# A change to a kernel

A Trainium2 kernel in Tile. Each change is traced through the code before it is run; then its result is given, and at the end why.

## The inputs

From the reference program:

~~~python
D_MODEL = 1024
BATCH = 1
SEQ = 512
DEPTH = 1
CHUNK = 64
Q_BLOCK = 128
DA_HEADS = 4
DA_HEAD_DIM = 64
DA_WIDTH = DA_HEADS * 2 * DA_HEAD_DIM
SB_HEADS = 8
SB_HEAD_DIM = 64
SB_WIDTH = SB_HEADS * SB_HEAD_DIM
MIX_WIDTH = DA_WIDTH + SB_WIDTH
IN_WIDTH = 3 * DA_WIDTH + 3 * SB_WIDTH
REL_BUCKETS = 32
REL_MAX_DIST = 128
N_GROUPS = 4
EXPERTS_PER_GROUP = 8
N_EXPERTS = N_GROUPS * EXPERTS_PER_GROUP
TOP_K = 2
EXPERT_HIDDEN = 512
MOE_BLOCK = 256
EPS = 1e-6
kernel_name = "hymba_diff_stickbreak_hmoe_block"
_drawn_inputs = setup_inputs
def setup_inputs(seed: int = 0) -> dict:
    key = jax.random.key(seed)
    ks = jax.random.split(key, 24)
    f32 = jnp.float32
    nrm = lambda k, shape, s: jax.random.normal(k, shape, f32) * s
    gain = lambda k, shape: 1.0 + 0.02 * jax.random.normal(k, shape, f32)
    return {
        "x": jax.random.normal(ks[0], (BATCH, SEQ, D_MODEL), f32),
        "g_attn": gain(ks[1], (DEPTH, D_MODEL)),
        "w_in": nrm(ks[2], (DEPTH, D_MODEL, IN_WIDTH), D_MODEL ** -0.5),
        "qn_g": gain(ks[3], (DEPTH, DA_HEAD_DIM)),
        "kn_g": gain(ks[4], (DEPTH, DA_HEAD_DIM)),
        "lam_q1": nrm(ks[5], (DEPTH, DA_HEAD_DIM), 0.1),
        "lam_k1": nrm(ks[6], (DEPTH, DA_HEAD_DIM), 0.1),
        "lam_q2": nrm(ks[7], (DEPTH, DA_HEAD_DIM), 0.1),
        "lam_k2": nrm(ks[8], (DEPTH, DA_HEAD_DIM), 0.1),
        "subln_g": gain(ks[9], (DEPTH, 2 * DA_HEAD_DIM)),
        "sb_out_g": gain(ks[10], (DEPTH, SB_HEAD_DIM)),
        "rel_bias": nrm(ks[11], (REL_BUCKETS, DA_HEADS), 0.5),
        "w_o": nrm(ks[12], (DEPTH, MIX_WIDTH, D_MODEL), MIX_WIDTH ** -0.5),
        "g_ffn": gain(ks[13], (DEPTH, D_MODEL)),
        "w_router_g": nrm(ks[14], (DEPTH, D_MODEL, N_GROUPS), D_MODEL ** -0.5),
        "b_router_g": nrm(ks[15], (DEPTH, N_GROUPS), 0.01),
        "w_router_e": nrm(ks[16], (DEPTH, D_MODEL, N_EXPERTS), D_MODEL ** -0.5),
        "b_router_e": nrm(ks[17], (DEPTH, N_EXPERTS), 0.01),
        "w1": nrm(ks[18], (DEPTH, N_EXPERTS, D_MODEL, EXPERT_HIDDEN), D_MODEL ** -0.5),
        "w3": nrm(ks[19], (DEPTH, N_EXPERTS, D_MODEL, EXPERT_HIDDEN), D_MODEL ** -0.5),
        "w2": nrm(ks[20], (DEPTH, N_EXPERTS, EXPERT_HIDDEN, D_MODEL), EXPERT_HIDDEN ** -0.5),
    }
def setup_inputs(seed=0):
    import zlib
    import numpy as np
    out = dict(_drawn_inputs(seed))
    spreads = {}
    factors = {'qn_g': 2.784,
     'kn_g': 3.315,
     'lam_q1': 64.0,
     'subln_g': 10.544,
     'sb_out_g': 8.513,
     'b_router_g': 64.0,
     'b_router_e': 29.975,
     'g_ffn': 5.13}
    for name, (base, spread) in spreads.items():
        noise = np.random.default_rng([zlib.crc32(name.encode()), seed]).standard_normal(out[name].shape)
        drawn = base * np.exp(spread * noise) if base else spread * noise
        out[name] = __import__('jax').numpy.asarray(drawn.astype(out[name].dtype))
    for name, factor in factors.items():
        out[name] = (out[name] * factor).astype(out[name].dtype)
    return out
~~~

## The kernel

This version passes the check below. Parts that the changes do not touch are left out, as marked.

~~~python
from contextlib import ExitStack
import numpy as np
import concourse.bass as bass
import concourse.tile as tile
from concourse import mybir
from concourse._compat import with_exitstack
F32 = mybir.dt.float32
F32R = mybir.dt.float32r
BF16 = mybir.dt.bfloat16
I32 = mybir.dt.int32
U32 = mybir.dt.uint32
AF = mybir.ActivationFunctionType
ALU = mybir.AluOpType
AX = mybir.AxisListType
PSUM = bass.MemoryType.PSUM
DRAM = bass.MemoryType.DRAM
P = 128
SEQ = 512
D = 1024
NT = SEQ // P
KC = D // P
NE = 32
HID = 512
# ... lines 24 to 30 stand in the diff
    def add(self, gen):
        self.gens.append(gen)
    def later(self, n, fn):
        self.due.append((self.tick + n, fn))
# ... lines 35 to 39 left out
    def step(self):
        self.tick += 1
        now = sorted((d for d in self.due if d[0] <= self.tick), key=lambda d: d[0])
        self.due = [d for d in self.due if d[0] > self.tick]
        for _, fn in now:
            fn()
        while self.gens:
            try:
                next(self.gens[0])
                return True
            except StopIteration:
                self.gens.pop(0)
        return False
    def fill(self, n):
        for _ in range(n):
            self.step()
    def flush(self):
        while self.due:
            now, self.due = sorted(self.due, key=lambda d: d[0]), []
            for _, fn in now:
                fn()
@with_exitstack
def tile_block(ctx: ExitStack, tc: tile.TileContext, a: dict, out: bass.AP):
    nc = tc.nc
    const = ctx.enter_context(tc.tile_pool(name="const", bufs=1, side="left"))
    dram = ctx.enter_context(tc.tile_pool(name="dram", bufs=1, space=DRAM))
    psum = ctx.enter_context(tc.tile_pool(name="psum", bufs=2, space=PSUM))
# ... lines 67 to 72 stand in the diff
    mixh = pool_mx.tile([P, NT, KC, P], F32R, name="mixh")
    mixl = pool_mx.tile([P, NT, KC, P], F32R, name="mixl")
    pool_mx.seal()
    pool_ht = tc.alloc_tile_pool(name="ht", bufs=1, side="right", reuse_waits="tile")
    ctx.enter_context(tc.manual_schedule())
    wv = Weave()
    x_in = a["x"][0].rearrange("(t p) d -> t p d", p=P)
# ... lines 80 to 86 stand in the diff
        x_t += [xt2[:, 0], xt2[:, 1]]
    g_tile = quad("kl", F32).rearrange("p a b c -> p a (b c)")
    g_all = g_tile[:, 0]
    r_tile = quad("kl", F32).rearrange("p a b c -> p a (b c)")
    oh_rel, vneg = r_tile[0:32, 0, 0:640], r_tile[0:4, 1, 0:640]
    COLS = {}
    for j in range(2):
# ... lines 94 to 129 stand in the diff
    ones_f = const.tile([P, P], F32, name="ones_f")
    nc.vector.memset(ones_f, 1.0)
    nc.gpsimd.affine_select(ident, ones_f, pattern=[[1, P]], compare_op=ALU.is_equal, fill=0.0,
                            base=0, channel_multiplier=-1)
    neg_half = const.tile([P, 8], F32, name="neg_half")
    nc.gpsimd.memset(neg_half, -0.5)
    def rstd_of(dst, ss, n, w):
        nc.vector.tensor_scalar(ss, ss, 1.0 / n, EPS, op0=ALU.mult, op1=ALU.add)
        nc.gpsimd.tensor_tensor(dst, ss, neg_half[:, :w], op=ALU.pow)
    hTh = pool_ht.tile([P, NT, KC, P], F32R, name="hTh")
    hTl = pool_ht.tile([P, NT, KC, P], F32R, name="hTl")
    sqs = [quad("kh", F32).rearrange("p a b c -> p a (b c)") for _ in range(2)]
    sqs = [sqs[t // 2][:, t % 2] for t in range(NT)]
    rs0 = const.tile([P, NT], F32, name="rs0")
    def square(t):
        ss = const.tile([P, 1], F32, tag="ss1", name="ss1", bufs=2)
        nc.scalar.activation(sqs[t], x_t[t], AF.Square, accum_out=ss)
        rstd_of(rs0[:, t:t + 1], ss, D, 1)
    def scale(t):
        for h in range(2):
            cs = slice(h * 512, h * 512 + 512)
            nc.vector.scalar_tensor_tensor(sqs[t][:, cs], x_t[t][:, cs], rs0[:, t:t + 1], g_all[:, cs],
                                           op0=ALU.mult, op1=ALU.mult)
    def turn_x(t, *between):
        for h in range(2):
            pb = bank("tr")
            for k in range(4):
                c = (4 * h + k) * P
                nc.tensor.transpose(pb[:, k * P:(k + 1) * P], sqs[t][:, c:c + P], ident)
            ph = pb.rearrange("p (k t) -> p k t", k=4)
            dh = hTh[:, t, 4 * h:4 * h + 4]
            nc.scalar.copy(dh, ph)
            for f in between[h:h + 1]:
# ... lines 163 to 168 stand in the diff
    high[0](), high[1](), low[0]()
    scale(0)
    square(1)
    low[1]()
    turn_x(0, high[2], high[3])
# ... lines 174 to 212 stand in the diff
        for f in todo or []:
            f()
    def rows_bundles(lh, ll, w, t0, pb, order, first_k=True, last_k=True):
        wh, wl = w
        for u in range(2):
            for n, k in enumerate(order):
                st, sp = first_k and n + u == 0, last_k and n == len(order) - 1 and u == 1
                for x, y, first, last in ((ll, wh, st, False), (lh, wl, False, False), (lh, wh, False, sp)):
                    nc.tensor.matmul(pb[:, u], lhsT=x[:, t0 + u, k], rhs=y[:, k], start=first, stop=last,
                                     skip_group_check=True)
                if n % 2 == 1:
                    yield
    def cols_bundles(w, c, pb):
        wh, wl = w
        cs = slice(c * P, (c + 1) * P)
        for k in range(KC):
            nc.tensor.matmul(pb, lhsT=wl[:, k, cs], rhs=hTh[:, :, k], start=(k == 0), stop=False)
            nc.tensor.matmul(pb, lhsT=wh[:, k, cs], rhs=hTl[:, :, k], start=False, stop=False)
# ... lines 231 to 236 left out
    def put_q(qs, src, gain=None):
# ... lines 238 to 241 left out
        def low():
            for e in range(2):
                hi, lo = halves(e)
                nc.vector.scalar_tensor_tensor(qs(lo, e), src(hi), g[e], qs(hi, e).bitcast(F32), op0=ALU.mult,
                                               op1=ALU.subtract)
        wv.chain((1, low))
    def put_k(kh, kl, src, gain=None):
# ... lines 249 to 252 left out
        def low():
            for e in range(2):
                hi, lo = halves(e)
                nc.vector.scalar_tensor_tensor(kl(hi, e), src(hi), g[e], kh(hi, e).bitcast(F32), op0=ALU.mult,
                                               op1=ALU.subtract)
# ... lines 258 to 266 left out
        for t0 in (0, 2):
# ... lines 268 to 270 left out
    def make_sb(i, n, res):
# ... lines 272 to 275 left out
        for c in range(2):
            pb = bank("mm")
            yield from cols_bundles(split[i], c, pb)
            src = lambda rows, pb=pb: pb[rows]
# ... lines 280 to 284 left out
    def make_da(i, n, res):
# ... lines 286 to 289 left out
        for t0 in (0, 2):
# ... lines 291 to 302 left out
            def turn(t0=t0, sq=sq):
# ... lines 304 to 309 left out
                src = lambda rows: pt[rows]
                if n == "q":
                    put_q(lambda r, e: res["q"][r, e, :, cs], src, gqk[:, 0:1])
                else:
                    put_k(lambda r, e: res["k"][0][r, e, :, cs], lambda r, e: res["k"][1][r, e, :, cs], src,
                          gqk[:, 1:2])
            wv.chain((1, total), (4, norm), (3, turn))
    def mix_out(*parts):
        for dh, dl, pb, gain in parts:
            nc.scalar.activation(dh, pb, AF.Copy, scale=gain)
        def low():
            for dh, dl, pb, gain in parts:
                nc.vector.scalar_tensor_tensor(dl, pb, gain, dh.bitcast(F32), op0=ALU.mult, op1=ALU.subtract)
        wv.chain((1, low))
    def scores(r, c, e, i):
        n = (i + 1) * P
        kh, kl = r["k"]
        q = r["q"][:, e, c, i * P:(i + 1) * P]
        pb = bank("sc")
# ... lines 329 to 340 stand in the diff
        ss = const.tile([P, 8], F32, tag="ho", name="ho", bufs=2)[:, :groups]
        rs = const.tile([P, 8], F32, tag="hr", name="hr", bufs=2)[:, :groups]
        nc.scalar.activation(sq, src, AF.Square)
        def total():
            nc.vector.reduce_sum(ss, sq, axis=AX.X)
            rstd_of(rs, ss, width, groups)
# ... lines 347 to 360 stand in the diff
            nc.gpsimd.affine_select(nsig[:, i * P:n], nsig[:, i * P:n], pattern=[[-1, P]],
                                    compare_op=ALU.is_gt, fill=1.0, base=0, channel_multiplier=1)
            nc.gpsimd.affine_select(sig[:, i * P:n], sig[:, i * P:n], pattern=[[-1, P]],
                                    compare_op=ALU.is_gt, fill=0.0, base=0, channel_multiplier=1)
            rev = nsig[:, n::-1]
            nc.vector.tensor_tensor_scan(rev, rev, ones_f[:, 0:1].to_broadcast([P, n + 1]), 1.0,
                                         op0=ALU.mult, op1=ALU.mult)
# ... lines 368 to 374 stand in the diff
                for u in range(2):
# ... lines 376 to 382 stand in the diff
                    for t in range(NT):
                        nc.tensor.transpose(pb[:, t * P:(t + 1) * P],
                                            o[:, 2 * t:2 * t + 2].rearrange("p e d -> p (e d)"), ident)
# ... lines 386 to 400 stand in the diff
        lp = const.tile([P, 64], F32, name="lam_p")
        for i in range(2):
            nc.vector.scalar_tensor_tensor(lp, lamv[:, 2 * i], 1.0, lamv[:, 2 * i + 1], op0=ALU.mult,
                                           op1=ALU.mult, accum_out=s2[:, i:i + 1])
# ... lines 405 to 412 stand in the diff
            mn = const.tile([P, 2], F32, tag="mn", name="mn", bufs=4)
            sm = const.tile([P, 2], F32, tag="sm", name="sm", bufs=4)
            rc = const.tile([P, 2], F32, tag="rc", name="rc", bufs=4)
            cf = const.tile([P, 1], F32, tag="cf", name="cf", bufs=4)
# ... lines 417 to 423 stand in the diff
                nc.scalar.activation(e[:, :n], e[:, :n], AF.Exp, bias=mn[:, m:m + 1], scale=-1.0,
                                     accum_out=sm[:, m:m + 1])
                p.append(e)
            ps[i, h] = (p, sm, rc, cf)
        def combine(i, h):
            n = (i + 1) * P
            p, sm, rc, cf = ps[i, h]
            nc.vector.reciprocal(rc, sm)
            nc.vector.scalar_tensor_tensor(cf, sm[:, 0:1], neg_lam, rc[:, 1:2], op0=ALU.mult, op1=ALU.mult)
# ... lines 433 to 439 stand in the diff
                outs[i // 2] = pool_at.tile([P, 2, 2, P], F32, tag="on", name="on", bufs=2)
            po, o = pos[i // 2][:, h, i % 2], outs[i // 2][:, h, i % 2]
            w = ws.pop((i, h))
# ... lines 443 to 445 left out
            nc.scalar.activation(o, po, AF.Copy, scale=ps.pop((i, h))[2][:, 0:1])
            if i % 2 == 1 and h == 1:
                o4 = outs[i // 2].rearrange("p h u d -> p (h u) d")
                sq = pool.tile([P, 4, P], F32, tag="osq", name="osq", bufs=1)
                def turn():
                    pb = bank("tr", (P, 2, 2, P))
                    for hh in range(2):
                        for u in range(2):
                            nc.tensor.transpose(pb[:, hh, u], o4[:, 2 * hh + u], ident)
                    ts_ = slice(i - 1, i + 1)
# ... lines 456 to 534 stand in the diff
    def load_parts(p):
        keys = [(n, h, e) for n in ("w1", "w3", "w2") for h in range(2) for e in range(2)]
        t = {}
        for n, h, e in keys:
            t[n, h, e] = ring_tile()
            if n != "w2":
                nc.sync.dma_start(t[n, h, e], (w1 if n == "w1" else w3)[2 * p + e, h])
            else:
                src = w2c if p == NP - 1 else w2
                nc.sync.dma_start(t[n, h, e].rearrange("p (j d) -> p j d", j=4 if p == NP - 1 else 2),
# ... lines 545 to 555 stand in the diff
    gf_bc = h2t
    gf = a["g_ffn"]
    nc.sync.dma_start(gf_bc, bass.AP(tensor=gf.tensor, offset=gf.offset, ap=[[0, P], [1, D]]))
    wr = pool_r.tile([P, KC, 36], F32, name="wr")
    rbias = pool_r.tile([P, 36], F32, name="rbias")
    raw_r = {}
    for n, c0, w in (("w_router_g", 0, 4), ("w_router_e", 4, 32)):
        raw_r[n] = pool_r.tile([P, 2, 4 * w], F32, name=f"raw_{n}")
# ... lines 564 to 597 stand in the diff
    rstd2 = pool_r.tile([P, NT], F32, name="rstd2")
    sq2 = pool_r.tile([P, 512], F32, name="sq2")
    def half_done(t, h):
        xh = xs[:, t, h * 512:(h + 1) * 512]
        nc.scalar.activation(sq2, xh, AF.Square, accum_out=ssq[:, t, h:h + 1])
        pb = bank("tr")
        xp = xh.rearrange("p (b r) -> p r b", r=4)
        for r in range(4):
            nc.tensor.transpose(pb[:, r * P:(r + 1) * P], xp[:, r], ident)
        x2T[2 * t + h] = pool_raw.tile([P, 4, P], F32, tag="w_raw", name="x2T", bufs=4)
        nc.scalar.copy(x2T[2 * t + h], pb.rearrange("p (k t) -> p k t", k=4))
    def norm_done(t):
        ss = const.tile([P, 1], F32, tag="ss1", name="ss1", bufs=2)
        nc.vector.tensor_tensor(ss, ssq[:, t, 0:1], ssq[:, t, 1:2], op=ALU.add)
        rstd_of(rstd2[:, t:t + 1], ss, D, 1)
    def logits(t):
        pl = bank("sc", (P, 36))
        for k in range(KC):
            nc.tensor.matmul(pl, lhsT=x2T[2 * t + k // 4][:, k % 4], rhs=wr[:, k], start=(k == 0), stop=(k == KC - 1))
        nc.vector.scalar_tensor_tensor(lg[:, t], pl, rstd2[:, t:t + 1], rbias, op0=ALU.mult, op1=ALU.add)
    def make_h2(t, eng):
        hs = h2t.rearrange("p (h c) -> p h c", h=2)
        for h in range(2):
            nc.vector.scalar_tensor_tensor(
                hs[:, h].rearrange("p (r b) -> p r b", r=4),
                xs[:, t, h * 512:(h + 1) * 512].rearrange("p (b r) -> p r b", r=4),
                rstd2[:, t:t + 1], gf_all[:, h], op0=ALU.mult, op1=ALU.mult)
        for h in range(2):
# ... lines 626 to 654 stand in the diff
    desc = tmp([P, 4], "desc")
    nc.gpsimd.iota(desc, pattern=[[-1, 4]], base=4, channel_multiplier=0, allow_small_or_imprecise_dtypes=True)
# ... lines 657 to 660 left out
    before = tmp([P, P], "before", BF16)
    nc.gpsimd.affine_select(before, ones_f, pattern=[[1, P]], compare_op=ALU.is_gt, fill=0.0,
# ... lines 663 to 670 left out
    nc.vector.tensor_tensor(ge, lgg, gmb, op=ALU.subtract)
# ... lines 672 to 716 left out
    def dispatch(oh, gt):
# ... lines 718 to 738 left out
        def finish():
# ... lines 740 to 749 left out
            for e in range(2):
                rows = slice(64 * e, 64 * e + 64)
# ... lines 752 to 774 left out
        pb = bank("tr", (P, 4, P))
# ... lines 776 to 781 left out
        nc.scalar.activation(yh, py, AF.Copy, scale=gsl)
        nc.vector.scalar_tensor_tensor(yl, py, gsl, yh.bitcast(F32), op0=ALU.mult, op1=ALU.subtract)
# ... lines 784 to 786 left out
        py = [bank("sc") for _ in range(2)]
# ... lines 788 to 800 left out
    def combine_half(y, oht, c, store=False):
        yh, yl = y
        for t_ in range(NT):
# ... lines 804 to 806 left out
            acc = xs[:, t_, c * 512:(c + 1) * 512]
# ... lines 808 to 818 left out
    nc.vector.scalar_tensor_tensor(den, e2[:, :, 0], 1.0, gs, op0=ALU.add, op1=ALU.mult)
    nc.vector.reciprocal(den, den)
    nc.vector.tensor_tensor(e2[:, :, 1], e2[:, :, 0], den, op=ALU.mult)
    nc.vector.tensor_tensor(a12[:, 0], a12[:, 0], den.unsqueeze(2).to_broadcast([P, NT, NE]), op=ALU.mult)
    nc.vector.tensor_tensor(a12[:, 1], a12[:, 1], e2[:, :, 1:2].to_broadcast([P, NT, NE]), op=ALU.mult)
    nc.vector.tensor_tensor(gate, a12[:, 0], a12[:, 1], op=ALU.add)
# ... lines 825 to 827 left out
    nc.vector.tensor_scalar(cint, cmax, -1.0, None, op0=ALU.add)
# ... lines 829 to 831 left out
    nc.vector.tensor_tensor(gate_hl[:, :, :, 1], gate, gate_hl[:, :, :, 0].bitcast(F32), op=ALU.subtract)
    turner = small([P, NT, P + 4], "turner", F32R)
    nc.vector.tensor_copy(turner[:, :, :P], ident.unsqueeze(1).to_broadcast([P, NT, P]))
    pool_r.release()
# ... lines 836 to 846 stand in the diff
                with tc.For_i(0, NP, 1) as iv:
                    rk, gt = wk("ork", [P, NT, 2]), wk("ogt", [P, NT, 2, 2])
                    nc.vector.tensor_copy(rk, rank[:, :, bass.ds(iv * 2, 2)])
                    nc.vector.tensor_copy(gt, gate_hl[:, :, bass.ds(iv * 2, 2)].bitcast(F32))
# ... lines 851 to 854 left out
                    def fetch(n, h, e):
                        t[n, h, e] = spare()
                        if n == "w2":
                            nc.sync.dma_start(t[n, h, e].rearrange("p (j d) -> p j d", j=2),
                                              w2[bass.ds(iv * 2 + e, 1), h].rearrange("o p j d -> p (o j) d"))
                        else:
                            src = w1 if n == "w1" else w3
                            nc.sync.dma_start(t[n, h, e],
                                              src[bass.ds(iv * 2 + e, 1), h].rearrange("o p f -> p (o f)"))
# ... lines 864 to 883 left out
    for p in range(NP):
# ... lines 885 to 898 left out
        sl = hidden(tiles, d)
        nd = None if p >= NP - 2 else pair_dispatch(p + 1)
        g = nd["gather"]() if nd else iter(())
        run(*([combine_half(prev[0], prev[1], 0)] if prev else []), (next(g) for _ in range(4 if nd else 0)))
# ... lines 903 to 906 left out
        if not last:
            prev = outputs(tiles, ht, d["gsl"]), d["oht"]
            tiles, d = nxt, nd
    yh, yl = new_y()
    for c in range(2):
        py = bank("sc")
        for j in range(4):
            for e in range(2):
                nc.tensor.matmul(py[64 * e:64 * e + 64], lhsT=ht[:, j, 64 * e:64 * e + 64],
# ... lines 916 to 925 stand in the diff
           (1, 17), (2, 18), (3, 19), (4, 20), (5, 21), (6, 22), (7, 23), (8, 24), (12, 25), (16, 26),
           (23, 27), (32, 28), (46, 29), (64, 30), (91, 31)]
def rel_onehot():
    rel = np.arange(-511, 129)
    oh = np.zeros((32, 640), np.float32)
    for i, (s, b) in enumerate(_STARTS):
# ... lines 932 to 934 left out
_INS = ['x', 'g_attn', 'w_in', 'qn_g', 'kn_g', 'lam_q1', 'lam_k1', 'lam_q2', 'lam_k2', 'subln_g',
        'sb_out_g', 'rel_bias', 'w_o', 'g_ffn', 'w_router_g', 'b_router_g', 'w_router_e', 'b_router_e',
        'w1', 'w3', 'w2']
def kernel(**inputs):
    import concourse.bacc as bacc
    from concourse.bass_utils import run_bass_kernel_spmd
# ... lines 941 to 952 left out
~~~

## The check

Each version is built for the chip and then run in the instruction-level simulator with its race detector on. The run must end, and the outputs must be finite and agree with the reference within bounds. A version can fail by a data race, a semaphore race, a deadlock, NaN or inf, wrong values, a read of memory that it has not written, or a refusal by the build. The simulator fills memory that was never written with NaN and refuses most reads of bytes that still belong to an earlier tile. Tile gives a tile its slot at its first write; tiles of one tag take their slots in the order in which the code first writes them, while other ready work may be reordered; a deadlock over slots is found when the kernel is built. The race detector takes semaphore waits and drains, with what follows from them, as order. Queue order serves between TensorE's matmuls and transposes, except in the row-tile case below; on another engine it does not order a compute instruction's write after an earlier compute instruction's read, whatever the distance. It also counts as data races, when nothing orders them, two engines on one PSUM bank and 32-partition quadrant, reads included; two matmuls from different row tiles of one tiling mode into one bank and quadrant; and two Pool instructions in which different Q7 cores both read or both write the same 16 partitions, the cores being counted from each operand's start partition. A wait on an engine's compute instruction covers its earlier compute instructions. Most reads of SBUF or PSUM bytes last written under another tensor's name are refused, padding included.

## Change 1, to the kernel above

~~~diff
--- before.py
+++ after.py
@@ -24,7 +24,6 @@
 SLOTS = 64
 EPS = 1e-6
 BIG = 1e30
-N_E1 = 12
 class Weave:
     def __init__(self):
         self.gens, self.due, self.tick = [], [], 0
@@ -67,6 +66,7 @@
     def bank(tag, shape=(P, 512), name=None):
         return psum.tile(list(shape), F32, tag=tag, name=name or f"ps_{tag}")
     pool_w8 = tc.alloc_tile_pool(name="w8", bufs=1, side="left", reuse_waits="tile")
+    pool_q8 = tc.alloc_tile_pool(name="q8", bufs=1, side="left", reuse_waits="tile")
     pool_raw = tc.alloc_tile_pool(name="raw", bufs=1, side="left", reuse_waits="tile")
     pool_at = tc.alloc_tile_pool(name="at", bufs=1, side="left", reuse_waits="tile")
     pool_mx = tc.alloc_tile_pool(name="mx", bufs=1, side="right", reuse_waits="tile")
@@ -80,7 +80,7 @@
     w_in = a["w_in"][0].rearrange("(k p) c -> p k c", p=P)
     w_o = a["w_o"][0].rearrange("(k p) c -> p k c", p=P)
     def quad(tag, dt=F32R):
-        return pool_at.tile([P, 2, 2, SEQ], dt, tag=tag, name=tag, bufs=2)
+        return pool_q8.tile([P, 2, 2, SEQ], dt, tag=tag, name=tag, bufs=2)
     x_t = []
     for _ in range(2):
         xt2 = quad("qs", F32).rearrange("p a b c -> p a (b c)")
@@ -94,36 +94,51 @@
         for i, n in enumerate(("q", "k", "v")):
             COLS["da", n, j] = 512 * i + 256 * j
             COLS["sb", n, j] = 1536 + 512 * i + 256 * j
-    ORDER = [("sb", "v", 0), ("sb", "q", 0), ("sb", "k", 0), ("sb", "q", 1), ("sb", "k", 1), ("sb", "v", 1),
-             ("da", "q", 0), ("da", "k", 0), ("da", "v", 0), ("da", "q", 1), ("da", "k", 1), ("da", "v", 1)]
-    SRC = [(w_in, COLS[c]) for c in ORDER] + [(w_o, 256 * c) for c in range(4)]
+    ORDER = [(g, n, j) for g in ("da", "sb") for j in range(2) for n in ("q", "k", "v")]
+    N_IN = len(ORDER)
+    KF = 6
+    PIECES = [(i, w_in[:, k:k + 2, COLS[c]:COLS[c] + 256], k // 2) for i, c in enumerate(ORDER)
+              for k in range(0, KC, 2)]
+    PIECES += [(N_IN + c, w_o[:, k:k + 2, 256 * c:256 * c + 256], k // 2) for c in range(4) for k in range(0, KF, 2)]
+    PIECES += [(N_IN + 4, w_o[:, KF:, 256 * c:256 * c + 256], c) for c in range(4)]
     raw, split = {}, {}
-    def load_w(i, k):
-        if i < len(SRC):
-            src, c0 = SRC[i]
-            raw[i, k] = pool_raw.tile([P, 2, 256], F32, tag="w_raw", name="w_raw", bufs=4)
-            nc.sync.dma_start(raw[i, k], src[:, k:k + 2, c0:c0 + 256])
+    def load_w():
+        if len(raw) < len(PIECES):
+            i, src, n = PIECES[len(raw)]
+            raw[i, n] = pool_raw.tile([P, 2, 256], F32, tag="w_raw", name="w_raw", bufs=4)
+            nc.sync.dma_start(raw[i, n], src)
     def split_pieces(i, eng):
-        if i >= len(SRC):
-            return []
-        wh = pool_w8.tile([P, KC, 256], F32R, tag="w_h", name="w_h", bufs=2)
-        wl = pool_w8.tile([P, KC, 256], F32R, tag="w_l", name="w_l", bufs=2)
+        wh = pool_w8.tile([P, 2048], F32R, tag="w_h", name="w_h", bufs=2)
+        wl = pool_w8.tile([P, 2048], F32R, tag="w_l", name="w_l", bufs=2)
+        if i == N_IN + 4:
+            wh, wl = (w.rearrange("p (k c) -> p k c", k=2) for w in (wh, wl))
+            part = lambda w, n: w[:, :, 256 * n:256 * n + 256]
+        else:
+            wh, wl = (w.rearrange("p (k c) -> p k c", c=256) for w in (wh, wl))
+            part = lambda w, n: w[:, 2 * n:2 * n + 2]
         split[i] = (wh, wl)
-        def high(k):
-            nc.scalar.copy(wh[:, k:k + 2], raw[i, k])
-        def low(k):
-            e = eng(k) if callable(eng) else eng
-            e.tensor_tensor(wl[:, k:k + 2], raw[i, k], wh[:, k:k + 2].bitcast(F32), op=ALU.subtract)
-            load_w(i + 1, k)
-        return [lambda f=f, k=k: f(k) for k in range(0, KC, 2) for f in (high, low)]
+        def high(n):
+            nc.scalar.copy(part(wh, n), raw[i, n])
+        def low(n):
+            eng.tensor_tensor(part(wl, n), raw[i, n], part(wh, n).bitcast(F32), op=ALU.subtract)
+            load_w()
+        return [lambda f=f, n=n: f(n) for j, _, n in PIECES if j == i for f in (high, low)]
     nc.sync.dma_start(x_t[0], x_in[0])
     ga = a["g_attn"]
     nc.scalar.dma_start(g_all, bass.AP(tensor=ga.tensor, offset=ga.offset, ap=[[0, P], [1, D]]))
-    load_w(0, 0)
-    load_w(0, 2)
+    gqk = const.tile([P, 2], F32, name="gqk")
+    gsub = const.tile([P, 1], F32, name="gsub")
+    gsb = const.tile([P, 1], F32, name="gsb")
+    col = lambda ap, n: bass.AP(tensor=ap.tensor, offset=ap.offset, ap=[[1, n], [1, 1]])
+    for m in range(2):
+        rows = slice(64 * m, 64 * m + 64)
+        nc.scalar.dma_start(gqk[rows, 0:1], col(a["qn_g"], 64))
+        nc.scalar.dma_start(gqk[rows, 1:2], col(a["kn_g"], 64))
+    load_w()
+    load_w()
     nc.sync.dma_start(x_t[1], x_in[1])
-    load_w(0, 4)
-    load_w(0, 6)
+    load_w()
+    load_w()
     for t in range(2, NT):
         nc.sync.dma_start(x_t[t], x_in[t])
     ident = const.tile([P, P], F32, name="ident")
@@ -163,6 +178,7 @@
                 f()
             nc.vector.tensor_tensor(hTl[:, t, 4 * h:4 * h + 4], ph, dh.bitcast(F32),
                                     op=ALU.subtract)
+    nc.gpsimd.tensor_scalar(gqk[:, 0:1], gqk[:, 0:1], -0.125, None, op0=ALU.mult)
     first = split_pieces(0, nc.gpsimd)
     high, low = first[0::2], first[1::2]
     square(0)
@@ -174,39 +190,31 @@
     low[2](), low[3]()
     scale(1)
     square(2)
-    gqk = const.tile([P, 2], F32, name="gqk")
-    gsub = const.tile([P, 1], F32, name="gsub")
-    gsb = const.tile([P, 1], F32, name="gsb")
     lamv = pool_at.tile([P, 4, 64], F32, name="lamv")
     rb = pool_at.tile([32, 4], F32, name="rb")
-    bt = pool_at.tile([P, 4, 512], F32, name="bt")
+    bt = pool_q8.tile([P, 4, 512], F32, tag="bt", name="bt")
     vdram = dram.tile([4, P, 640], F32, name="vdram")
-    col = lambda ap, n: bass.AP(tensor=ap.tensor, offset=ap.offset, ap=[[1, n], [1, 1]])
     def small_loads():
         nc.sync.dma_start(rb, a["rel_bias"])
         nc.sync.dma_start(oh_rel, a["rel_onehot"])
         for m in range(2):
-            rows = slice(64 * m, 64 * m + 64)
-            nc.sync.dma_start(gsb[rows], col(a["sb_out_g"], 64))
-            nc.sync.dma_start(gqk[rows, 0:1], col(a["qn_g"], 64))
-            nc.sync.dma_start(gqk[rows, 1:2], col(a["kn_g"], 64))
+            nc.sync.dma_start(gsb[64 * m:64 * m + 64], col(a["sb_out_g"], 64))
         nc.sync.dma_start(gsub, col(a["subln_g"], 128))
         for i, n in enumerate(("lam_q1", "lam_k1", "lam_q2", "lam_k2")):
             s = a[n]
             nc.sync.dma_start(lamv[:, i], bass.AP(tensor=s.tensor, offset=s.offset, ap=[[0, P], [1, 64]]))
     def bias_rows():
-        nc.vector.tensor_scalar(gqk[:, 0:1], gqk[:, 0:1], -0.125, None, op0=ALU.mult)
         nc.vector.tensor_scalar(gsub, gsub, 0.8, None, op0=ALU.mult)
         for c0, c1 in ((0, 512), (512, 640)):
             pb = bank("o")
             nc.tensor.matmul(pb[:4, :c1 - c0], lhsT=rb, rhs=oh_rel[:, c0:c1], start=True, stop=True)
             nc.scalar.mul(vneg[:, c0:c1], pb[:4, :c1 - c0], -1.0)
         nc.sync.dma_start(vdram, vneg.unsqueeze(1).to_broadcast([4, P, 640]))
-    def with_split(i, bundles, eng=None, at=(5, 6, 7, 8, 9, 10, 11, 12)):
+    def with_split(i, bundles, at=(5, 6, 7, 8, 9, 10, 11, 12)):
         todo = None
         for n, b in enumerate(bundles):
             if n == at[0]:
-                todo = split_pieces(i + 1, eng or nc.vector)
+                todo = split_pieces(i + 1, nc.vector)
             if n in at and todo:
                 todo.pop(0)()
             yield b
@@ -329,12 +337,12 @@
         nc.tensor.matmul(pb[:, :n], lhsT=q, rhs=kl[:, e, c, :n], start=True, stop=False)
         nc.tensor.matmul(pb[:, :n], lhsT=q, rhs=kh[:, e, c, :n], start=False, stop=True)
         return pb
-    def transposed(src, i, pool, tag, bufs):
+    def transposed(src, i, pool):
         n = (i + 1) * P
         pb = bank("tr")
         for j in range(i + 1):
             nc.tensor.transpose(pb[:, j * P:(j + 1) * P], src[:, j * P:(j + 1) * P], ident)
-        dst = pool.tile([P, NT, P], F32, tag=tag, name=tag, bufs=bufs)
+        dst = pool.tile([P, NT, P], F32, tag="pT", name="pT", bufs=3)
         nc.scalar.copy(dst[:, :i + 1], pb[:, :n].rearrange("p (j t) -> p j t", t=P))
         return dst
     def head_norm(o, src, sq, groups, width, after):
@@ -347,14 +355,12 @@
         def norm():
             nc.vector.tensor_tensor(o, src, rs.unsqueeze(2).to_broadcast([P, groups, width]), op=ALU.mult)
         wv.chain((1, total), (4, norm), (3, after))
-    def sb_attention(pool, j, r, per_step):
-        tasks = [(c, i, e) for c in range(2) for i in range(NT) for e in range(2)]
+    def sb_tasks(pool, j, r, rows):
         sigs, ats, pos = {}, {}, {}
         def weights(c, i, e):
             n = (i + 1) * P
             z = scores(r, c, e, i)
-            sig = pool.tile([P, SEQ], F32, tag="sig", name="sig", bufs=3)
-            nsig = pool.tile([P, SEQ + 1], F32, tag="nsig", name="nsig", bufs=3)
+            sig, nsig = (pool.tile([P, SEQ + 1], F32, tag="p", name="p", bufs=8) for _ in range(2))
             nc.scalar.activation(nsig[:, :n], z[:, :n], AF.Sigmoid, scale=-0.125)
             nc.scalar.activation(sig[:, :n], z[:, :n], AF.Sigmoid, scale=0.125)
             nc.gpsimd.memset(nsig[:, n:n + 1], 1.0)
@@ -368,7 +374,7 @@
             nc.gpsimd.tensor_tensor(sig[:, :n], sig[:, :n], nsig[:, 1:n + 1], op=ALU.mult)
             sigs[c, i, e] = sig
         def values(c, i, e):
-            if (i, e) == (0, 0):
+            if (i, e) == (rows[c][0], 0):
                 pos[c] = bank("o", (P, NT, 2, 64))
             at = ats.pop((c, i, e))
             for s in range(i + 1):
@@ -376,7 +382,7 @@
                     nc.tensor.matmul(pos[c][64 * u:64 * u + 64, i, e], lhsT=at[:, s, 64 * u:64 * u + 64],
                                      rhs=r["v"][:, s, P * c + 64 * e:P * c + 64 * e + 64], start=(s == 0),
                                      stop=(s == i))
-            if (i, e) == (NT - 1, 1):
+            if (i, e) == (rows[c][-1], 1):
                 o = pool_at.tile([P, 8, 64], F32, tag="on", name="on", bufs=2)
                 def turn():
                     pb = bank("tr")
@@ -386,15 +392,9 @@
                     ck = 4 + 2 * j + c
                     mix_out((mixh[:, :, ck], mixl[:, :, ck], pb.rearrange("p (t q) -> p t q", q=P), gsb))
                 head_norm(o, pos[c].rearrange("p t e d -> p (t e) d"), o, 8, 64, turn)
-        for n in range(len(tasks) + 3):
-            if 0 <= n - 2 < len(tasks):
-                k = tasks[n - 2]
-                ats[k] = transposed(sigs.pop(k), k[1], pool, "aT", 3)
-            if n < len(tasks):
-                weights(*tasks[n])
-            if n >= 3:
-                values(*tasks[n - 3])
-            wv.fill(per_step(n))
+        def turn_w(c, i, e):
+            ats[c, i, e] = transposed(sigs.pop((c, i, e)), i, pool)
+        return [(weights, None, turn_w, values, (c, i, e)) for c in range(2) for i in rows[c] for e in range(2)]
     neg_lam = const.tile([P, 1], F32, name="neg_lam")
     def make_lambda():
         s2 = const.tile([P, 2], F32, name="lam_s")
@@ -405,8 +405,7 @@
         nc.scalar.activation(s2, s2, AF.Exp)
         nc.vector.tensor_tensor(neg_lam, s2[:, 1:2], s2[:, 0:1], op=ALU.subtract)
         nc.vector.tensor_scalar(neg_lam, neg_lam, -0.2, None, op0=ALU.add)
-    def da_attention(pool, j, r, per_step, bt):
-        tasks = [(i, h) for i in range(NT) for h in range(2)]
+    def da_tasks(pool, j, r):
         ps, ws, rcs, pos, outs = {}, {}, {}, {}, {}
         def weights(i, h):
             n = (i + 1) * P
@@ -417,7 +416,7 @@
             p = []
             for m in range(2):
                 z = scores(r, h, m, i)
-                e = pool.tile([P, SEQ], F32, tag="p", name="p", bufs=6)
+                e = pool.tile([P, SEQ + 1], F32, tag="p", name="p", bufs=8)
                 nc.vector.tensor_tensor_reduce(e[:, :n], z[:, :n], bt[:, 2 * j + h, 384 - i * P:512],
                                                scale=1.0, scalar=3e38, op0=ALU.add, op1=ALU.min,
                                                accum_out=mn[:, m:m + 1])
@@ -433,7 +432,7 @@
             nc.vector.scalar_tensor_tensor(p[0][:, :n], p[1][:, :n], cf, p[0][:, :n], op0=ALU.mult,
                                            op1=ALU.add)
         def turn_w(i, h):
-            ws[i, h] = transposed(ps[i, h][0][0], i, pool, "wT", 3)
+            ws[i, h] = transposed(ps[i, h][0][0], i, pool)
         def values(i, h):
             if i % 2 == 0 and h == 0:
                 pos[i // 2] = bank("o", (P, 2, 2, P))
@@ -456,79 +455,40 @@
                     mix_out(*((mixh[:, ts_, 2 * j + hh], mixl[:, ts_, 2 * j + hh], pb[:, hh], gsub)
                               for hh in range(2)))
                 head_norm(o4, o4, sq, 4, P, turn)
-        for n in range(len(tasks) + 3):
-            if 0 <= n - 2 < len(tasks):
-                turn_w(*tasks[n - 2])
+        return [(weights, combine, turn_w, values, (i, h)) for i in range(NT) for h in range(2)]
+    def attention(tasks, fills, lag):
+        for n in range(len(tasks) + 4):
+            for m in range(n):
+                if m < len(tasks) and m + lag(m) == n:
+                    tasks[m][2](*tasks[m][4])
             if n < len(tasks):
-                weights(*tasks[n])
-            if n >= 3:
-                values(*tasks[n - 3])
-            k = per_step(n)
+                tasks[n][0](*tasks[n][4])
+            for m in range(n):
+                if m < len(tasks) and m + lag(m) + 1 == n:
+                    tasks[m][3](*tasks[m][4])
+            k = fills(n)
             wv.fill(k // 2)
-            if 0 <= n - 1 < len(tasks):
-                combine(*tasks[n - 1])
+            if 0 <= n - 1 < len(tasks) and tasks[n - 1][1]:
+                tasks[n - 1][1](*tasks[n - 1][4])
             wv.fill(k - k // 2)
     res = {(g, j): {} for g in ("sb", "da") for j in range(2)}
     for i, (g, n, j) in enumerate(ORDER):
         r = res[g, j]
         gen = make_v(i, r) if n == "v" else (make_sb(i, n, r) if g == "sb" else make_da(i, n, r))
         wv.add(with_split(i, gen))
-    pool_w = tc.alloc_tile_pool(name="sbw", bufs=1, side="left", reuse_waits="tile")
-    small_loads()
-    wv.fill(2)
-    turn_x(1)
-    scale(2)
-    square(3)
-    wv.fill(4)
-    turn_x(2)
-    scale(3)
-    wv.fill(4)
-    turn_x(3)
-    wv.fill(14)
-    bias_rows()
-    wv.fill(8)
-    nc.sync.dma_start(bt, bass.AP(tensor=vdram.tensor, offset=vdram.offset + 127,
-                                    ap=[[639, P], [640 * P, 4], [1, 512]]))
-    nc.vector.memset(bt[0:64, :, 448:512], BIG)
-    wv.fill(17)
-    sb_attention(pool_w, 0, res["sb", 0], lambda n: 3 if n < 16 else 0)
-    sb_attention(pool_w, 1, res["sb", 1], lambda n: 3 if n < 16 else 0)
-    pool_w.release()
-    pool_w = tc.alloc_tile_pool(name="daw", bufs=1, side="left", reuse_waits="tile")
-    make_lambda()
-    wv.fill(2)
-    da_attention(pool_w, 0, res["da", 0], lambda n: 4, bt)
-    KFIRST, KLAST = (4, 5, 6, 7, 0, 1), (2, 3)
-    part0 = {}
-    def out_start():
-        for t0 in (0, 2):
-            part0[t0] = bank("mm", (P, 2, 256))
-            yield from rows_bundles(mixh, mixl, split[12], t0, part0[t0], KFIRST, last_k=False)
-    wv.add(with_split(12, out_start(), at=(2, 3, 4, 5, 6, 7, 8, 9)))
-    wv.fill(8)
-    da_attention(pool_w, 1, res["da", 1], lambda n: 2, bt)
-    wv.flush()
-    while wv.step():
-        pass
-    pool_ht.release()
-    h2h = mixh.rearrange("p t (h r) q -> p t h (r q)", h=2)
-    h2l = mixl.rearrange("p t (h r) q -> p t h (r q)", h=2)
-    pool_xs = tc.alloc_tile_pool(name="xs", bufs=1, side="right", reuse_waits="tile")
-    xs = pool_xs.tile([P, NT, D], F32, name="xs")
-    pool_xs.seal()
-    for t in range(NT):
-        nc.sync.dma_start(xs[:, t], x_in[t])
-    pool_w.release()
-    pool_at.release()
     w1 = a["w1"][0].rearrange("e (h p r) f -> e h p (r f)", h=2, p=P)
     w3 = a["w3"][0].rearrange("e (h p r) f -> e h p (r f)", h=2, p=P)
     w2 = a["w2"][0].rearrange("e (h j p) d -> e h p j d", h=2, p=P)
     w2c = a["w2"][0].rearrange("e (j p) (c d) -> e c p j d", p=P, c=2)
     NP = NE // 2
-    slots, ring = [], [0]
+    pools = {"w8": pool_w8, "q8": pool_q8}
+    slots, ring = [("xs", "e0", 1), ("xs", "e1", 1), ("q8", "bt", 1)], [0]
+    slots += [("q8", tag, 2) for tag in ("qs", "kl", "kh", "qs", "kl", "kh")]
+    slots += [("n", f"n{i}", 1) for i in range(3)]
+    slots += [("w8", tag, 2) for tag in ("w_h", "w_l", "w_h", "w_l")]
     def slot_tile(i):
         pool, tag, bufs = slots[i % len(slots)]
-        return pool.tile([P, 2048], F32, tag=tag, name=tag, bufs=bufs)
+        return pools[pool].tile([P, 2048], F32, tag=tag, name=tag, bufs=bufs)
     def ring_tile():
         ring[0] += 1
         return slot_tile(ring[0] - 1)
@@ -545,11 +505,67 @@
                                   src[2 * p + e, h])
             yield t
         yield t
+    loads = load_parts(0)
+    x_tile = []
+    def open_x():
+        pool_ht.release()
+        pools["xs"] = tc.alloc_tile_pool(name="xs", bufs=1, side="right", reuse_waits="tile")
+        xs = pools["xs"].tile([P, NT, D], F32, name="xs")
+        for t in range(NT):
+            nc.sync.dma_start(xs[:, t], x_in[t])
+        x_tile.append(xs)
+        next(loads), next(loads)
+        pools["xs"].seal()
+    def add_x(t0, nt, c0, pb):
+        w = 512 // nt
+        acc = x_tile[0][:, t0:t0 + nt, c0:c0 + w]
+        nc.vector.tensor_tensor(acc, pb, acc, op=ALU.add)
+    def out_first(c):
+        if c == 0:
+            open_x()
+        for t0 in (0, 2):
+            pb = bank("mm", (P, 2, 256))
+            yield from rows_bundles(mixh, mixl, split[N_IN + c], t0, pb, range(KF))
+            add_x(t0, 2, 256 * c, pb)
+    for c in range(4):
+        wv.add(with_split(N_IN + c, out_first(c), at=(2, 3, 4, 5, 6, 7, 8, 9)))
+    pool_w = tc.alloc_tile_pool(name="pw", bufs=1, side="left", reuse_waits="tile")
+    small_loads()
+    wv.fill(2)
+    turn_x(1)
+    scale(2)
+    square(3)
+    wv.fill(4)
+    turn_x(2)
+    scale(3)
+    wv.fill(4)
+    turn_x(3)
+    wv.fill(8)
+    bias_rows()
+    wv.fill(8)
+    nc.sync.dma_start(bt, bass.AP(tensor=vdram.tensor, offset=vdram.offset + 127,
+                                    ap=[[639, P], [640 * P, 4], [1, 512]]))
+    wv.fill(20)
+    nc.vector.memset(bt[0:64, :, 448:512], BIG)
+    make_lambda()
+    wv.fill(2)
+    up, down = tuple(range(NT)), tuple(reversed(range(NT)))
+    tasks = (da_tasks(pool_w, 0, res["da", 0]) + da_tasks(pool_w, 1, res["da", 1])
+             + sb_tasks(pool_w, 0, res["sb", 0], (up, up)) + sb_tasks(pool_w, 1, res["sb", 1], (up, down)))
+    attention(tasks, lambda n: 6 if n < 16 else 2 if n < 32 else 3 if n < 48 else 2, lambda n: 2 if n < 16 else 3)
+    while wv.step():
+        pass
+    wv.flush()
+    xs = x_tile[0]
+    h2h = mixh.rearrange("p t (h r) q -> p t h (r q)", h=2)
+    h2l = mixl.rearrange("p t (h r) q -> p t h (r q)", h=2)
+    pool_w.release()
+    pool_at.release()
     pool_r = tc.alloc_tile_pool(name="rt", bufs=1, side="left", reuse_waits="tile")
-    pool_e1 = tc.alloc_tile_pool(name="experts1", bufs=1, side="right", reuse_waits="tile")
-    slots += [(pool_e1, f"e{i}", 1) for i in range(N_E1)]
-    slots += [(pool_w8, tag, 2) for tag in ("w_h", "w_l", "w_h", "w_l")]
-    loads = load_parts(0)
+    pools["n"] = tc.alloc_tile_pool(name="experts", bufs=1, side="right", reuse_waits="tile")
+    for tiles in loads:
+        pass
+    pools["n"].seal()
     gfp = pool_r.tile([P, 2, 4], F32, name="gfp")
     nc.sync.dma_start(gfp, a["g_ffn"][0].rearrange("(h p r) -> p h r", h=2, p=P))
     h2t = pool_r.tile([P, D], F32, name="h2t")
@@ -564,34 +580,12 @@
         nc.sync.dma_start(raw_r[n], a[n][0].rearrange("(h p r) c -> p h (r c)", h=2, p=P))
     for s, c0, n in ((a["b_router_g"], 0, 4), (a["b_router_e"], 4, 32)):
         nc.sync.dma_start(rbias[:, c0:c0 + n], bass.AP(tensor=s.tensor, offset=s.offset, ap=[[0, P], [1, n]]))
-    def add_x(t0, nt, c0, pb):
-        acc = xs[:, t0:t0 + nt, c0:c0 + 512 // nt]
-        nc.vector.tensor_tensor(acc, pb, acc, op=ALU.add)
-    for t0 in (0, 2):
-        for _ in rows_bundles(mixh, mixl, split[12], t0, part0[t0], KLAST, first_k=False):
-            pass
-        add_x(t0, 2, 0, part0[t0])
     gf_all = pool_r.tile([P, 2, 4, P], F32, name="gf_all")
-    pieces = []
-    for c in (1,):
-        for t0 in (0, 2):
-            pb = bank("mm", (P, 2, 256))
-            for n, _ in enumerate(rows_bundles(mixh, mixl, split[13], t0, pb, range(KC))):
-                if t0 == 0 and n == 1:
-                    next(loads), next(loads)
-                    pieces = split_pieces(14, nc.vector)
-                if pieces:
-                    pieces.pop(0)()
-            add_x(t0, 2, 256, pb)
     nc.gpsimd.tensor_copy(gf_all, gf_bc.rearrange("p (h b r) -> p h r b", h=2, r=4))
     for n, c0, w in (("w_router_g", 0, 4), ("w_router_e", 4, 32)):
         nc.vector.tensor_tensor(wr[:, :, c0:c0 + w], raw_r[n].rearrange("p h (r c) -> p (h r) c", r=4),
                                 gfp.rearrange("p h r -> p (h r)").unsqueeze(2).to_broadcast([P, KC, w]),
                                 op=ALU.mult)
-    for _ in range(N_E1 - 2):
-        tiles = next(loads)
-    for f in split_pieces(15, nc.vector):
-        f()
     x2T = {}
     lg = pool_r.tile([P, NT, 36], F32, name="lg")
     ssq = pool_r.tile([P, NT, 2], F32, name="ssq")
@@ -626,29 +620,27 @@
             nc.scalar.copy(h2h[:, t, h], hs[:, h])
         for h in range(2):
             eng.tensor_tensor(h2l[:, t, h], hs[:, h], h2h[:, t, h].bitcast(F32), op=ALU.subtract)
+    def out_last(t):
+        wh, wl = split[N_IN + 4]
+        for h in range(2):
+            pb = bank("mm")
+            for k in range(2):
+                for x, y in ((mixl, wh), (mixh, wl), (mixh, wh)):
+                    nc.tensor.matmul(pb, lhsT=x[:, t, KF + k], rhs=y[:, k, 512 * h:512 * h + 512],
+                                     start=(k == 0 and x is mixl), stop=(k == 1 and x is mixh and y is wh))
+            add_x(t, 1, 512 * h, pb)
     for t in range(NT):
-        pb = bank("mm", (P, 2, 256))
-        for u in range(2):
-            wh, wl = split[14 + u]
-            for k in range(KC):
-                nc.tensor.matmul(pb[:, u], lhsT=mixl[:, t, k], rhs=wh[:, k], start=(k == 0), stop=False)
-                nc.tensor.matmul(pb[:, u], lhsT=mixh[:, t, k], rhs=wl[:, k], start=False, stop=False)
-                nc.tensor.matmul(pb[:, u], lhsT=mixh[:, t, k], rhs=wh[:, k], start=False, stop=(k == KC - 1))
-                if (u, k) == (0, 3):
-                    half_done(t, 0)
-                if t > 0:
-                    if (u, k) == (0, 5):
-                        half_done(t - 1, 1)
-                        norm_done(t - 1)
-                    if (u, k) == (1, 4):
-                        logits(t - 1)
-                        make_h2(t - 1, nc.gpsimd)
-        add_x(t, 1, 512, pb.rearrange("p u c -> p (u c)"))
-    half_done(NT - 1, 1)
+        out_last(t)
+        if t > 0:
+            half_done(t - 1, 0), half_done(t - 1, 1)
+            norm_done(t - 1)
+            logits(t - 1)
+            make_h2(t - 1, nc.gpsimd)
+    half_done(NT - 1, 0), half_done(NT - 1, 1)
     norm_done(NT - 1)
     logits(NT - 1)
     ahead = load_parts(1)
-    for _ in range(len(slots) - N_E1):
+    for _ in range(4):
         next(ahead)
     small = lambda shape, name, dt=F32: const.tile(list(shape), dt, name=name)
     tmp = lambda shape, name, dt=F32: pool_r.tile(list(shape), dt, name=name)
@@ -836,11 +828,11 @@
     pool_raw.release()
     work = tc.alloc_tile_pool(name="work", bufs=1, side="left", reuse_waits="tile")
     def overflow():
-        n = len(slots)
         turn = [0]
+        spares = [i for i in range(len(slots) - 12) if slots[(ring[0] + i) % len(slots)][2] == 1]
         def spare():
             turn[0] += 1
-            return slot_tile(ring[0] + (turn[0] - 1) % (n - 12))
+            return slot_tile(ring[0] + spares[(turn[0] - 1) % len(spares)])
         with tc.If(rounds > 0):
             with tc.For_i(0, rounds, 1):
                 nc.vector.tensor_scalar(rank, rank, -float(SLOTS), None, op0=ALU.add)
@@ -916,10 +908,11 @@
                                  rhs=tiles["w2", c, e][:, j * 512:(j + 1) * 512], start=(j == 0), stop=(j == 3))
         put_y(yh[:, c], yl[:, c], py, d["gsl"])
         run(combine_half((yh, yl), d["oht"], c, store=True))
-    pool_e1.release()
-    pool_xs.release()
+    pools["n"].release()
+    pools["xs"].release()
     pool_mx.release()
     work.release()
+    pool_q8.release()
     pool_w8.release()
 _STARTS = [(-511, 15), (-90, 14), (-63, 13), (-45, 12), (-31, 11), (-22, 10), (-15, 9), (-11, 8),
            (-7, 7), (-6, 6), (-5, 5), (-4, 4), (-3, 3), (-2, 2), (-1, 1), (0, 0),
~~~

### Trace

1. The diff in order.
   - `N_E1` goes.
   - A pool `q8` is added on the left; `quad` and `bt` move into it.
   - `ORDER` puts da first. `PIECES` replaces `SRC`, and w_o is cut into k 0..5 (four column blocks) and k 6..7 (one split of width 1024).
   - `gqk` is loaded on the scalar queue and scaled on gpsimd.
   - The attention pools merge into `pw`: tag `p` bufs 8, tag `pT` bufs 3.
   - Both attentions become task lists run by `attention`.
   - `open_x` and `out_first` join the weave.
   - `slots` now names xs e0/e1, bt, six q8 entries, three `n` entries and four w8 entries.
   - `out_last` replaces the column-half loop. `spare` keeps only slots with bufs 1. The releases follow.

2. Raw pieces. There are 12·4 + 4·3 + 4 = 64. Four are loaded first, and each `low` ends in `load_w()`, so the low of piece j loads piece j+4 into the same one of 4 `w_raw` slots, after the last read of it was emitted. For i = 12 there are three pieces, six functions, fitting the eight places in `at`. `part` fills k 0..5, and `rows_bundles(..., range(KF))` reads only 0..5. For i = 16 the view is [P,2,1024], filled in four column parts of 256 and read as `y[:, k, 512*h:...]`. All of it is written first.

3. Step counts. `rows_bundles` with 8 k yields 4 per u, 8 per bank, 16 per generator. The end of `cols_bundles` is left out; the old fills (49 before the first attention, then 48 in each sb attention) agree with 16. The new fills before attention are 2+4+4+8+8+20+2 = 48, three generators. Is hTh written in time? Rows 0..3 are first read at steps 1, 5, 9 and 13; `turn_x(1..3)` are emitted after 2, 6 and 10 steps. It is.

4. Does da head 0 have q, k and v? The k generator's second bank ends at step 33; its chain puts the turn near 41 and the low near 42, before 48. The last v copy falls at step 49, inside the fills of n=0, while `values` first runs at n=3. Group da1 starts at n=8, after 96 steps; its k generator ends at 80, with turns by about 89 and low by 90. Group sb1 starts at n=32, step 176. The c=1 half of its k is written at 176 to 178, but task 32 is c=0 and c=1 begins at n=40. Its v rows 0,1 are copied at 185; the first `values` is at n=36, step 188. Row 2 is needed at n=40, step 200, and is copied at 193.

5. Can the quad tags deadlock? Each has two slots.
   - `qs`: x_t is read through `scale(3)`, after 6 steps; the da0 q write is near step 17.
   - `kl`: g_tile ends at `scale(3)`. r_tile ends at the vdram DMA, emitted in `bias_rows` after 18 steps; da0 takes g_tile's slot near 34 and da1 takes r_tile's after 64.
   - Group sb0 q is first written at step 104, after da0's last scores at n=7 (step 90). Group sb1 q is at 152, after n=15.
   Every new first write comes after the emitted last read.

6. Tag `p`. A da task takes two tiles and is turned two trips later; an sb task takes two and is turned three trips later, before that trip's `weights`. At most three tasks, six tiles, remain, plus two new: 8. At n=16 task 14 is turned and at n=17 task 15; sb 16 waits until 19. `nsig` is written before `sig` though created after it, which only swaps slots. Column n of `nsig` is set by the memset, so the scan reads nothing unwritten. `pT` holds two of its three. The last task, 47, has values at 47+3+1 = 51, the last trip of `range(52)`.

7. PSUM and `on`. The sb `o` bank of c=0 ends at n=27 and its norm comes five ticks later; the third sb bank is taken at n=36. With rows down, the bank opens at i=3 and closes at (0, 1), matching both conditions. A start there clears only written bits of finished groups, whose data the Trainium skill says stays. `on` is next taken after its turn, eight ticks at two or more per trip.

8. Suspicion: does `out_first(0)` read mix chunk 5 before it is written? Chunks 0..3 are da, 4 and 5 sb0. Task 31 has values at n=35, tick 48+96+32+9 = 185. Its chain gives total 186, norm 190, turn 193, low 194. The generator starts in step 193, and `step` runs due functions before `next`. Its third bundle, step 195, reads k=4,5. Both halves of chunk 5 precede it. The margin is one tick, and `chain` itself is left out. Chunks 6 and 7 are only read by `out_last`, after `wv.flush()`.

9. `open_x` frees ht at step 193, after the last generator that reads hTh. ht is 32 KiB; xs 16 + e0 8 + e1 8 = 32 KiB. The x DMAs write all of xs before `add_x` reads it. `add_x` with nt=1 has the operand shapes of the old call.

10. Expert slots: 2+1+6+3 = 12, plus 4 = 16 as before. `next(loads)` twice uses slots 0,1; the remainder fills 2..11 after `pools["n"]` exists. `ahead` takes the four w8 slots after `out_last`. Late space: q8 56 + xs 32 + n 24 equals the old bt-free sum 16 + 96 = 112. During attention pw is 8·2080 + 6144 + 2048 = 24,832 bytes against about 20 KiB before; const and at are partly left out, so that total cannot be formed.

11. The seal on xs and n comes before later `tile` calls on existing tags. The printed lines do not settle what `seal` refuses. In `overflow`, if it is emitted with ring 192, i = 0..2 are spare, e0, e1 and bt, free of the last pair's slots 4..15; the number of tiles it holds together is left out.

12. Tail: `half_done(t-1)` follows `out_last(t-1)`, so xs is complete. `make_h2(t-1)` overwrites mix rows t-1 after their last matmul. x2T uses two of four `w_raw` slots per t. `gqk` scaling on gpsimd is SBUF only and precedes its first use near step 17.

13. No fault was found. The riskiest new access is the chunk 5 read in step 8, closed by the low at 194, one tick before the read in step 195. What remains is unseen space, `seal` and the overflow slots. The forecast is a pass.

Verdict before the run: it passes the check (chance of passing: 77 in 100).

### Result

The version passed the check.

## Why change 1 passed

A near version deadlocked:

~~~text
DeadlockException: Deadlock detected!
Tile qs_6542 (needed by I-6442, BassTileConditionalBlock from kernel.py::833) is waiting for a slot of tag 'qs' (without tag= or offset=, a tile's tag is its name) of pool 'q8' (bufs=2); only 1 of that tag's slots is held (by qs_6291), but this control-flow block can't start until as many are free as its body uses.
If the tiles on a line above must be live at the same time, raise bufs= for their tag or give some of them another tag.
  line 939, in kernel: with tile.TileContext(nc) as tc:
~~~

From that version to this one (the hunks that bear on the fault; one other is left out):

~~~diff
--- before.py
+++ after.py
@@ -477,15 +477,47 @@
         gen = make_v(i, r) if n == "v" else (make_sb(i, n, r) if g == "sb" else make_da(i, n, r))
         wv.add(with_split(i, gen))
-    x_pool = {}
+    w1 = a["w1"][0].rearrange("e (h p r) f -> e h p (r f)", h=2, p=P)
+    w3 = a["w3"][0].rearrange("e (h p r) f -> e h p (r f)", h=2, p=P)
+    w2 = a["w2"][0].rearrange("e (h j p) d -> e h p j d", h=2, p=P)
+    w2c = a["w2"][0].rearrange("e (j p) (c d) -> e c p j d", p=P, c=2)
+    NP = NE // 2
+    pools = {"w8": pool_w8, "q8": pool_q8}
+    slots, ring = [("xs", "e0", 1), ("xs", "e1", 1), ("q8", "bt", 1)], [0]
+    slots += [("q8", tag, 2) for tag in ("qs", "kl", "kh", "qs", "kl", "kh")]
+    slots += [("n", f"n{i}", 1) for i in range(3)]
+    slots += [("w8", tag, 2) for tag in ("w_h", "w_l", "w_h", "w_l")]
+    def slot_tile(i):
+        pool, tag, bufs = slots[i % len(slots)]
+        return pools[pool].tile([P, 2048], F32, tag=tag, name=tag, bufs=bufs)
+    def ring_tile():
+        ring[0] += 1
+        return slot_tile(ring[0] - 1)
+    def load_parts(p):
+        keys = [(n, h, e) for n in ("w1", "w3", "w2") for h in range(2) for e in range(2)]
+        t = {}
+        for n, h, e in keys:
+            t[n, h, e] = ring_tile()
+            if n != "w2":
+                nc.sync.dma_start(t[n, h, e], (w1 if n == "w1" else w3)[2 * p + e, h])
+            else:
+                src = w2c if p == NP - 1 else w2
+                nc.sync.dma_start(t[n, h, e].rearrange("p (j d) -> p j d", j=4 if p == NP - 1 else 2),
+                                  src[2 * p + e, h])
+            yield t
+        yield t
+    loads = load_parts(0)
+    x_tile = []
     def open_x():
         pool_ht.release()
-        x_pool["xs"] = tc.alloc_tile_pool(name="xs", bufs=1, side="right", reuse_waits="tile")
-        xs = x_pool["xs"].tile([P, NT, D], F32, name="xs")
+        pools["xs"] = tc.alloc_tile_pool(name="xs", bufs=1, side="right", reuse_waits="tile")
+        xs = pools["xs"].tile([P, NT, D], F32, name="xs")
         for t in range(NT):
             nc.sync.dma_start(xs[:, t], x_in[t])
-        x_pool["x"] = xs
+        x_tile.append(xs)
+        next(loads), next(loads)
+        pools["xs"].seal()
     def add_x(t0, nt, c0, pb):
         w = 512 // nt
-        acc = x_pool["x"][:, t0:t0 + nt, c0:c0 + w]
+        acc = x_tile[0][:, t0:t0 + nt, c0:c0 + w]
         nc.vector.tensor_tensor(acc, pb, acc, op=ALU.add)
     def out_first(c):
@@ -521,47 +553,18 @@
     tasks = (da_tasks(pool_w, 0, res["da", 0]) + da_tasks(pool_w, 1, res["da", 1])
              + sb_tasks(pool_w, 0, res["sb", 0], (up, up)) + sb_tasks(pool_w, 1, res["sb", 1], (up, down)))
-    attention(tasks, lambda n: 6 if n < 16 else 2 + n % 2 if n < 48 else 2, lambda n: 2 if n < 32 else 3)
+    attention(tasks, lambda n: 6 if n < 16 else 2 if n < 32 else 3 if n < 48 else 2, lambda n: 2 if n < 16 else 3)
     while wv.step():
         pass
     wv.flush()
-    xs = x_pool["x"]
+    xs = x_tile[0]
     h2h = mixh.rearrange("p t (h r) q -> p t h (r q)", h=2)
     h2l = mixl.rearrange("p t (h r) q -> p t h (r q)", h=2)
     pool_w.release()
     pool_at.release()
-    w1 = a["w1"][0].rearrange("e (h p r) f -> e h p (r f)", h=2, p=P)
-    w3 = a["w3"][0].rearrange("e (h p r) f -> e h p (r f)", h=2, p=P)
-    w2 = a["w2"][0].rearrange("e (h j p) d -> e h p j d", h=2, p=P)
-    w2c = a["w2"][0].rearrange("e (j p) (c d) -> e c p j d", p=P, c=2)
-    NP = NE // 2
-    slots, ring = [], [0]
-    def slot_tile(i):
-        pool, tag, bufs = slots[i % len(slots)]
-        return pool.tile([P, 2048], F32, tag=tag, name=tag, bufs=bufs)
-    def ring_tile():
-        ring[0] += 1
-        return slot_tile(ring[0] - 1)
-    def load_parts(p):
-        keys = [(n, h, e) for n in ("w1", "w3", "w2") for h in range(2) for e in range(2)]
-        t = {}
-        for n, h, e in keys:
-            t[n, h, e] = ring_tile()
-            if n != "w2":
-                nc.sync.dma_start(t[n, h, e], (w1 if n == "w1" else w3)[2 * p + e, h])
-            else:
-                src = w2c if p == NP - 1 else w2
-                nc.sync.dma_start(t[n, h, e].rearrange("p (j d) -> p j d", j=4 if p == NP - 1 else 2),
-                                  src[2 * p + e, h])
-            yield t
-        yield t
     pool_r = tc.alloc_tile_pool(name="rt", bufs=1, side="left", reuse_waits="tile")
-    pool_n = tc.alloc_tile_pool(name="experts", bufs=1, side="right", reuse_waits="tile")
-    slots += [(x_pool["xs"], "e0", 1), (x_pool["xs"], "e1", 1), (pool_q8, "bt", 1)]
-    slots += [(pool_q8, tag, 2) for tag in ("qs", "kl", "kh", "qs", "kl", "kh")]
-    slots += [(pool_n, f"n{i}", 1) for i in range(3)]
-    slots += [(pool_w8, tag, 2) for tag in ("w_h", "w_l", "w_h", "w_l")]
-    loads = load_parts(0)
+    pools["n"] = tc.alloc_tile_pool(name="experts", bufs=1, side="right", reuse_waits="tile")
     for tiles in loads:
         pass
+    pools["n"].seal()
     gfp = pool_r.tile([P, 2, 4], F32, name="gfp")
     nc.sync.dma_start(gfp, a["g_ffn"][0].rearrange("(h p r) -> p h r", h=2, p=P))
@@ -826,9 +829,9 @@
     work = tc.alloc_tile_pool(name="work", bufs=1, side="left", reuse_waits="tile")
     def overflow():
-        n = len(slots)
         turn = [0]
+        spares = [i for i in range(len(slots) - 12) if slots[(ring[0] + i) % len(slots)][2] == 1]
         def spare():
             turn[0] += 1
-            return slot_tile(ring[0] + (turn[0] - 1) % (n - 12))
+            return slot_tile(ring[0] + spares[(turn[0] - 1) % len(spares)])
         with tc.If(rounds > 0):
             with tc.For_i(0, rounds, 1):
~~~

The place most easily broken is `overflow`, whose `tc.If` / `tc.For_i` body takes weight tiles through `spare`. Sixteen pairs of 12 tiles bring `ring[0]` to 192 if all loads are emitted first (the call is left out), and 192 % 16 = 0. Pair 15 then holds tiles 180 to 191, indices 4 to 15: one `qs`, both `kl`, both `kh`, the three `n` slots and all four w8 slots. Free are 0 to 3: `e0`, `e1`, `bt` and the other `qs`.

The near version's `(turn[0] - 1) % (n - 12)` cycled over all four. Its message says of this control-flow block that it can't start until as many of that tag's slots are free as its body uses. One `qs` was held by `qs_6291`, likely pair 15's tile at index 6, and the single free one did not suffice, so the body evidently counts two. The holder likely waits for code after the block.

Now `spares` requires `slots[(ring[0] + i) % len(slots)][2] == 1`, giving [0, 1, 2]. Each is the only slot of its tag, and no tile of pair 15 shares those tags. In the earlier passing kernel the same arithmetic reached `e0` to `e3`, all with bufs 1. The near version's different attention fills and lag were not run apart.

On a chip. No chip run of this version is shown, and a pass in the simulator leaves that open.

The trace in hindsight. The forecast was right, but its reasons only partly close the real risk. Step 11 came nearest: it found `e0`, `e1` and `bt` free of "slots 4..15", but not why the bufs filter matters when index 3, `qs`, is free as well.

Step 6 overcounts: "at most three tasks, six tiles, remain, plus two new: 8". An sb task n-3 is turned before `weights` of n, so tasks n-2 and n-1 remain, each with `sig` alone, since `nsig` is last read inside `weights`. Of the da tasks, turned a trip sooner, only n-1 remains, with two tiles. Either way that is two tiles plus two, 4 of 8.

The pass settles the doubts over space, `seal` and the overflow slots for build and simulator. Steps 4, 5 and 8 rest on the left-out `chain` and generator ends; step 11 on the left-out `overflow` call and body.

To carry over. When a ring of weight slots is rebuilt from tags with several bufs, check each ring tag used inside a Tile control-flow block: slots held across the block by tiles that its body does not use, plus those its body counts, must fit that tag's bufs, even if the ring index itself looks free.
